# A change to a kernel

A Trainium2 kernel in raw Bass. Each change is traced through the code before it is run; then its result is given, and at the end why.

## The inputs

From the reference program:

~~~python
D_MODEL = 1024
BATCH = 1
SEQ = 256
DEPTH = 2
N_MIXERS = 2
N_HEADS = 16
HEAD_DIM = D_MODEL // N_HEADS
MOBA_BLOCK = 256
MOBA_TOPK = 3
Q_CHUNK = 128
POOL_WINDOWS = (2, 4, 8, 16)
N_POOL_GROUPS = len(POOL_WINDOWS)
POOL_GROUP_DIM = D_MODEL // N_POOL_GROUPS
D_FF = ((8 * D_MODEL // 3 + 127) // 128) * 128
N_ATTN_LAYERS = (DEPTH + N_MIXERS - 1) // N_MIXERS
N_POOL_LAYERS = DEPTH // N_MIXERS
EPS = 1e-6
NEG = -1e30
kernel_name = "hybrid_moba_pool_macaron"
_drawn_inputs = setup_inputs
def setup_inputs(seed: int = 0) -> dict:
    key = jax.random.key(seed)
    ks = jax.random.split(key, 11)
    f32 = jnp.float32
    x = jax.random.normal(ks[0], (BATCH, SEQ, D_MODEL), f32)
    ln_gains = 1.0 + 0.02 * jax.random.normal(ks[1], (DEPTH, 3, D_MODEL), f32)
    ffn_w_gate = jax.random.normal(ks[2], (DEPTH, 2, D_MODEL, D_FF), f32) * D_MODEL ** -0.5
    ffn_w_up = jax.random.normal(ks[3], (DEPTH, 2, D_MODEL, D_FF), f32) * D_MODEL ** -0.5
    ffn_w_down = jax.random.normal(ks[4], (DEPTH, 2, D_FF, D_MODEL), f32) * D_FF ** -0.5
    attn_w_qkv = jax.random.normal(ks[5], (N_ATTN_LAYERS, D_MODEL, 3 * D_MODEL), f32) * D_MODEL ** -0.5
    attn_w_o = jax.random.normal(ks[6], (N_ATTN_LAYERS, D_MODEL, D_MODEL), f32) * D_MODEL ** -0.5
    pool_w = jax.random.normal(ks[7], (N_POOL_LAYERS, N_POOL_GROUPS, POOL_GROUP_DIM, POOL_GROUP_DIM), f32) * POOL_GROUP_DIM ** -0.5
    pool_scale = 1.0 + 0.1 * jax.random.normal(ks[8], (N_POOL_LAYERS, D_MODEL), f32)
    final_gain = 1.0 + 0.02 * jax.random.normal(ks[9], (D_MODEL,), f32)
    return {"x": x, "ln_gains": ln_gains, "ffn_w_gate": ffn_w_gate, "ffn_w_up": ffn_w_up,
            "ffn_w_down": ffn_w_down, "attn_w_qkv": attn_w_qkv, "attn_w_o": attn_w_o,
            "pool_w": pool_w, "pool_scale": pool_scale, "final_gain": final_gain}
def setup_inputs(seed=0):
    import zlib
    import numpy as np
    out = dict(_drawn_inputs(seed))
    spreads = {}
    factors = {}
    for name, (base, spread) in spreads.items():
        noise = np.random.default_rng([zlib.crc32(name.encode()), seed]).standard_normal(out[name].shape)
        drawn = base * np.exp(spread * noise) if base else spread * noise
        out[name] = __import__('jax').numpy.asarray(drawn.astype(out[name].dtype))
    for name, factor in factors.items():
        out[name] = (out[name] * factor).astype(out[name].dtype)
    return out
~~~

## The kernel

This version passes the check below. Parts that the changes do not touch are left out, as marked.

~~~python
from contextlib import ExitStack
import concourse.bass as bass
from concourse import mybir
def build_trunk(nc, x_in, ln_gains, w_gate, w_up, w_down, w_qkv, w_o, pool_w, pool_scale, final_gain, out):
    f32 = mybir.dt.float32
    f32r = mybir.dt.float32r
    ALU = mybir.AluOpType
    ACT = mybir.ActivationFunctionType
    AX = mybir.AxisListType
    P = 128
    SEQ, D = x_in.shape[1], x_in.shape[2]
    F = w_gate.shape[3]
    DC = D // P
    FC = F // P
    TT = SEQ // P
    DB = DC // 2
    GW = 256
    GM = GW // P
    GROUPS = F // GW
    HD = 64
    HEADS = D // HD
    QH = GW // HD
    QUADS = HEADS // QH
    WINDOWS = (2, 4, 8, 16)
    NPG = len(WINDOWS)
    EPS = 1e-6
    NEG = -1e30
    ROWS = DC * GW
    RAW = 3
    FIRST = 3
    STEPS = ((0,), (1,), (2, 3), (4, 5), (6, 7))
    PAIRS = ((0, 1), (2, 3), (4, 5), (6, 7))
    SPL = 4
    EARLY = 6
    DOWN_CHUNKS = [min(DC, FC - c) for c in range(0, FC, DC)]
    OW = 512
    TK = ROWS // OW
    TOKEN_CHUNKS = [min(TK, FC - c) for c in range(0, FC, TK)]
    assert F % GW == 0 and SEQ == 2 * P and GM * D == ROWS and D == 2 * OW
    GU_TILES = 2 * GROUPS
    DOWN_TILES = DB * len(DOWN_CHUNKS)
    assert DOWN_TILES == 2 * len(TOKEN_CHUNKS)
    FFN_TILES = GU_TILES + DOWN_TILES
    ATT_TILES = 4 * QUADS
    COUNTS = 3 + 3 * NPG
    CONSTS = COUNTS + 1 + 5 + NPG * 3 * TT
    FFN0, ATT0, FFN1 = 0, FFN_TILES, FFN_TILES + ATT_TILES
# ... lines 48 to 50 left out
    TILES = FFN3 + FFN_TILES
    FFN_BASE = (FFN0, FFN1, FFN2, FFN3)
    FFN_NORM = (0, 2, 3, 5)
    NEXT_NORM = (1, 3, 4)
    FOLDS = (0, 1, 2, 3, 4, 5)
    FIRST_HALF = (0, 0, 1, 0)
    def gu_half(f, j):
        return 4 * ((j + FIRST_HALF[f]) % 2)
    def down_bank(f, d):
        return (gu_half(f, GROUPS) + d) % 8
    def first_pieces(n):
        return STEPS if n == 0 else PAIRS
    def step_of(k):
        return [s for s, ks in enumerate(STEPS) if k in ks][0]
    def step_tiles(s):
        return [(n, s if n == 0 else s - 1) for n in range(FIRST) if n == 0 or s]
    def stats_bank(norm):
        return {0: 7, 1: 4, 2: 7, 3: 3, 4: 4, 5: 7}[norm]
    ctx = ExitStack()
    with ctx:
        def sb(name, shape, dt=f32):
            return ctx.enter_context(nc.sbuf_tensor(name, shape, dt))
        def sem(name):
            return ctx.enter_context(nc.semaphore(name))
        raw = sb("raw", [P, RAW, ROWS])
        w_hi = sb("w_hi", [P, SPL, ROWS], f32r)
        w_lo = sb("w_lo", [P, SPL, ROWS], f32r)
        x = sb("x", [P, DC, SEQ])
        xg = sb("xg", [P, DC, 2, SEQ], f32r)
        xg_hi, xg_lo = xg[:, :, 0, :], xg[:, :, 1, :]
        h_all = sb("h_all", [P, FC, 2, SEQ], f32r)
        o_hi, o_lo = h_all[:, 0:DC, 0, :], h_all[:, 0:DC, 1, :]
        NORM_ROWS = 6 * DC
        gains_rows = sb("gains_rows", [NORM_ROWS, P])
        late_rows = sb("late_rows", [DC, P])
        gains = sb("gains", [P, 64])
        ident = sb("ident", [P, P])
        ones = sb("ones", [P, P])
        table = sb("table", [P, 2])
        sq_sum = sb("sq_sum", [P, SEQ])
        mean = sb("mean", [P, SEQ + TT])
        rms_sq = sb("rms_sq", [P, SEQ + TT])
        rstd = sb("rstd", [P, SEQ + TT])
        rstd_t = rstd[:, 0:SEQ]
        rstd_p = rstd[:, SEQ:SEQ + TT]
        half_rstd = sb("half_rstd", [P, SEQ])
        scratch = sb("scratch", [P, 4, GM * SEQ])
        g_sb, s_sb, u_sb, h_sb = [scratch[:, c, :].rearrange("p (m t) -> p m t", m=GM) for c in range(4)]
        q_sb, k_sb = [scratch[:, 2 * c:2 * c + 2, :].rearrange("p b (m t) -> p b m t", m=GM) for c in range(2)]
        pool_u = scratch[:, :, :].rearrange("p g (t e) -> p g t e", t=TT)
        v_sb = sb("v_sb", [P, 2, TT, GW])
        SC = 3 * P
# ... lines 103 to 117 left out
        psum = ctx.enter_context(nc.psum_tensor("psum", [P, 8, 2 * SEQ], f32))
        def bank(b):
            return psum[:, b, :]
        def acc_bank(b):
            return psum[:, b, :].rearrange("p (m t) -> p m t", m=2)
        def main_part(b, count):
            return psum[:, b:b + count, 0:SEQ]
        def corr_part(b, count):
            return psum[:, b:b + count, SEQ:2 * SEQ]
        def pool_acc(g, t):
            return psum[:, g // 2 + 2 * t, (g % 2) * GW:(g % 2 + 1) * GW]
        def token_acc(t, o):
            return psum[:, 4 + 2 * o + t, :]
        last_share = psum[:, 0, 0:GW]
        ACT_COLS = 3 * P
        def out_cols(t, a, b):
            return scratch[:, :, :].rearrange("p (t o) d -> p t (o d)", t=TT)[:, t, a:b]
        def x_acc(d):
            s = step_of(d)
            at = STEPS[s].index(d) * SEQ
            return psum[:, 6 + s % 2, at:at + SEQ]
        def y_acc(d):
            return psum[:, 4 + d // 2, (d % 2) * SEQ:(d % 2 + 1) * SEQ]
# ... lines 141 to 153 left out
        consts_built = sem("consts_built")
        hi_split = sem("hi_split")
        lo_split = sem("lo_split")
        tile_used = sem("tile_used")
# ... lines 158 to 166 left out
        h_lo_done = sem("h_lo_done")
        y_done = sem("y_done")
        y_sum = sem("y_sum")
        x_T = sem("x_T")
        wo_pair = sem("wo_pair")
        pool_pair = sem("pool_pair")
        pooled = sem("pooled")
        pool_product = sem("pool_product")
        x_done = sem("x_done")
        xg_hi_done = sem("xg_hi_done")
        xg_lo_done = sem("xg_lo_done")
        sq_done = sem("sq_done")
        sq_added = sem("sq_added")
        sq_sum_done = sem("sq_sum_done")
        stats_done = sem("stats_done")
        inv_mean_done = sem("inv_mean_done")
        root_done = sem("root_done")
        newton = sem("newton")
        rstd_done = sem("rstd_done")
        half_rstd_done = sem("half_rstd_done")
        gains_T = sem("gains_T")
        gains_done = sem("gains_done")
        qkv_scaled = sem("qkv_scaled")
        first_v = sem("first_v")
        qk_corr = sem("qk_corr")
        qk_sum = sem("qk_sum")
        score_done = sem("score_done")
        score_biased = sem("score_biased")
        max_done = sem("max_done")
        exp_done = sem("exp_done")
        inv_done = sem("inv_done")
        prob_done = sem("prob_done")
        probT_done = sem("probT_done")
        probT_copied = sem("probT_copied")
        pv_done = sem("pv_done")
        o_hi_done = sem("o_hi_done")
        o_lo_done = sem("o_lo_done")
        inv_cnt_done = sem("inv_cnt_done")
        pool_u_scaled = [sem(f"pool_u_scaled{t}") for t in range(TT)]
        last_but_one_squared = sem("last_but_one_squared")
        last_but_one_added = sem("last_but_one_added")
        gain_loaded = sem("gain_loaded")
        token_sum = sem("token_sum")
        token_half = sem("token_half")
        x_tok_T = sem("x_tok_T")
        x_tok_copied = sem("x_tok_copied")
        x_tok_done = sem("x_tok_done")
        token_squared = sem("token_squared")
        out_gained = sem("out_gained")
# ... lines 216 to 223 left out
        poolw_v = pool_w.rearrange("l g (m p) e -> l p g m e", p=P)
        def col_tile(ring, n):
            return ring[:, n % SPL, :].rearrange("p (k f) -> p k f", k=DC)
        def row_tile(ring, n):
            return ring[:, n % SPL, :].rearrange("p (m d) -> p m d", m=GM)
        def down_tile(f, pair, part):
            return FFN_BASE[f] + GU_TILES + len(DOWN_CHUNKS) * pair + part
        def token_tile(o, part):
            return FFN3 + GU_TILES + len(TOKEN_CHUNKS) * o + part
        def token_cols(ring, n, chunks):
            return ring[:, 0:chunks * OW].rearrange("p (s k f) -> p k s f", s=2, k=chunks)
        def tile_size(n):
            for f, n0 in enumerate(FFN_BASE):
                at = n - n0 - GU_TILES
                if 0 <= at < DOWN_TILES:
                    if f == 3:
                        return TOKEN_CHUNKS[at % len(TOKEN_CHUNKS)] * OW
                    return DOWN_CHUNKS[at % len(DOWN_CHUNKS)] * GW
            return ROWS
        def loads(n):
            return n // RAW + 1 + len([i for i in range(token_tile(0, 0), n + 1) if i % RAW == n % RAW])
        GAIN_COL = [0, DC, 2 * DC, 3 * DC, 4 * DC, 5 * DC]
        POOL_SCALE_COL = 6 * DC
        def gain(norm, d):
            return gains[:, GAIN_COL[norm] + d:GAIN_COL[norm] + d + 1]
        def head_bank(quad, hh):
            return (4, 5, 6, 7)[hh] if quad < QUADS - 1 else (1, 2, 0, 3)[hh]
        def o_bank(quad):
            return 3 if quad < QUADS - 1 else 1
        def v_acc(j, t):
            return psum[:, 0, t * GW:(t + 1) * GW] if j else psum[:, 6 + t, 0:GW]
        def qk_acc(s):
            return psum[:, 2 * s:2 * s + 2, :]
        def wait_y(eng, f, d):
            if d % 2 == 0:
                eng.wait_ge(y_done, DB * f + d // 2 + 1)
            else:
                eng.wait_ge(tile_used, down_tile(f, d // 2, len(DOWN_CHUNKS) - 1) + 1)
        def wait_pair(eng, norm, c):
            if norm == 2:
                if c < DB - 1:
                    eng.wait_ge(wo_pair, c + 1)
                else:
                    eng.wait_ge(tile_used, FFN1)
            else:
                if c < DB - 1:
                    eng.wait_ge(pool_pair, c + 1)
                else:
                    eng.wait_ge(pooled, 1)
        block = ctx.enter_context(nc.Block())
        @block.sync
        def _(sp):
            x_v = x_in[0].rearrange("(t p) d -> p t d", p=P)
            def load(n, dst_shape, src):
                if n >= RAW:
                    sp.wait_ge(lo_split, n - RAW + 1)
                dst = raw[:, n % RAW, 0:tile_size(n)]
                sp.dma_start(dst_shape(dst), src).then_inc(raw_loaded[n % RAW], 16)
            def cols(dst):
                return dst.rearrange("p (k f) -> p k f", f=GW)
            def rows(dst):
                return dst.rearrange("p (m d) -> p m d", m=GM)
# ... lines 286 to 342 left out
        def _(pool):
            built = [0]
            def step(ins):
                built[0] += 1
                ins.then_inc(consts_built, 1)
                pool.wait_ge(consts_built, built[0])
            step(pool.memset(ident[:, :], 0.0))
            step(pool.affine_select(out=ident[:, :], in_=ident[:, :], compare_op=ALU.not_equal, fill=1.0,
# ... lines 351 to 380 left out
        def _(pe):
            def weights(n):
                pe.wait_ge(lo_split, n + 1)
            def mm(out, stationary, moving, start=False, stop=False):
                return nc.tensor.matmul(out, stationary, moving, start=start, stop=stop, skip_group_check=True)
            def passes(out, hi, lo, rhi, rlo, start, stop):
                mm(out, hi, rhi, start=start)
                mm(out, hi, rlo)
                return mm(out, lo, rhi, stop=stop)
            def split_products(terms):
                for b, hi, lo, both, start, stop in terms:
                    mm(psum[:, b, :], hi, both.rearrange("p s t -> p (s t)"), start=start)
                for b, hi, lo, both, start, stop in terms:
                    last = mm(psum[:, b, SEQ:2 * SEQ], lo, both[:, 0, :], stop=stop)
                return last
            def statistics(norm):
                b = stats_bank(norm)
                pe.wait_ge(sq_sum_done, FOLDS.index(norm) + 1)
                if norm != 4:
                    last = mm(psum[:, b, 0:SEQ], ones[:, :], sq_sum[:, :], start=True, stop=True)
                for t in range(TT if norm in (1, 4) else 0):
                    last = mm(psum[:, b, SEQ + t:SEQ + t + 1], sq_sum[:, t * P:(t + 1) * P], ones[:, 0:1],
                              start=True, stop=True)
                last.then_inc(stats_done, 1)
            def residual_transposes():
                for t in range(TT):
                    for d in range(DC):
                        last = nc.tensor.transpose(psum[:, 2 * t + d // 4, (d % 4) * P:(d % 4 + 1) * P],
                                                   x[:, d, t * P:(t + 1) * P], ident[:, :])
                    last.then_inc(x_tok_T, 1)
            def ffn(f):
# ... lines 412 to 429 left out
                def gate_up(j):
                    for side, summed in enumerate((gate_sum, up_sum)):
                        weights(n0 + 2 * j + side)
                        if j >= 2:
                            pe.wait_ge(summed, g0 + j - 1)
                        elif side == 1:
                            pe.wait_ge(inv_mean_done, norm + 1)
                        column_chunks(j, side, range(DC))
# ... lines 438 to 473 left out
                def token_down_last():
# ... lines 475 to 478 left out
                    for s, out in enumerate((token_acc(1, 1)[:, 0:GW], last_share)):
                        if s == 1:
                            pe.wait_ge(x_tok_copied, 1)
                        for c in range(TOKEN_CHUNKS[part]):
# ... lines 483 to 485 left out
                            last = mm(out, h_all[:, k, 1, toks], hi[:, c, s, :], stop=(k == FC - 1))
                        last.then_inc(tile_used if s else token_half, 1)
                if f == 0:
                    for s in range(len(STEPS)):
# ... lines 490 to 543 left out
            def x_transposes(s):
                pe.wait_ge(x_loaded[s], 16)
                if s > 1:
                    pe.wait_ge(x_done, STEPS[s - 2][-1] + 1)
                for d in STEPS[s]:
                    for t in range(TT):
                        last = nc.tensor.transpose(x_acc(d)[:, t * P:(t + 1) * P], x_tok[:, t, d * P:(d + 1) * P],
                                                   ident[:, :])
                last.then_inc(x_T, 1)
            pe.wait_ge(consts_built, 2)
            def idle_transposes(count):
                for _ in range(count):
                    nc.tensor.transpose(psum[:, 2, 0:P], ident[:, :], ident[:, :])
# ... lines 557 to 563 left out
            idle_transposes(3)
            pe.wait_ge(consts_built, 3)
            pe.wait_ge(gains_done, 1)
            ffn(0)
            def column_product(n, banks, norm=None, stats_norm=None):
                hi, lo = col_tile(w_hi, n), col_tile(w_lo, n)
                for k in range(DC):
                    if norm is not None:
                        pe.wait_ge(xg_lo_done, norm * DC + k + 1)
                    if stats_norm is not None and k == DC // 2:
                        statistics(stats_norm)
                    last = split_products([(banks[m], hi[:, k, m * P:(m + 1) * P], lo[:, k, m * P:(m + 1) * P],
                                            xg[:, k], k == 0, k == DC - 1) for m in range(GM)])
                last.then_inc(tile_used, 1)
            def row_product(n, src_hi, src_lo, first=False, final=False, halfway=None):
                hi, lo = row_tile(w_hi, n), row_tile(w_lo, n)
                for d in range(DC):
                    if halfway and d == DC // 2:
                        halfway()
                    for m in range(GM):
                        cols = slice(d * P, (d + 1) * P)
                        last = passes(y_acc(d), hi[:, m, cols], lo[:, m, cols], src_hi[:, m, :], src_lo[:, m, :],
                                      start=(first and m == 0 and d % 2 == 0), stop=(final and m == GM - 1))
                    if final and d % 2 and d < DC - 1:
                        last.then_inc(wo_pair, 1)
                last.then_inc(tile_used, 1)
            def qkv_tile(j, s, norm=None, stats_norm=None):
                n = ATT0 + 3 * j + s
                weights(n)
                if s == 0:
                    if j:
                        pe.wait_ge(qkv_scaled, 3 * j)
                    else:
                        pe.wait_ge(x_done, DC + 6)
                elif s == 1:
                    if j > 1:
                        pe.wait_ge(o_lo_done, j - 1)
                elif j:
                    pe.wait_ge(qkv_scaled, 3 * j + 1)
                if s < 2:
                    column_product(n, (2 * s, 2 * s + 1), norm, stats_norm)
                    return
                hi, lo = col_tile(w_hi, n), col_tile(w_lo, n)
                for t in range(TT):
                    toks = slice(t * P, (t + 1) * P)
                    for k in range(DC):
                        out = v_acc(j, t)
                        mm(out, xg_hi[:, k, toks], hi[:, k, :], start=(k == 0))
                        mm(out, xg_hi[:, k, toks], lo[:, k, :])
                        last = mm(out, xg_lo[:, k, toks], hi[:, k, :], stop=(k == DC - 1))
                    if j == 0 and t == 0:
                        last.then_inc(first_v, 1)
                last.then_inc(tile_used, 1)
            def out_tile(j, halfway=None):
                n = ATT0 + 3 * QUADS + j
                weights(n)
                pe.wait_ge(o_lo_done, j + 1)
                chunks = slice(GM * j, GM * (j + 1))
                row_product(n, o_hi[:, chunks, :], o_lo[:, chunks, :], first=(j == 0), final=(j == QUADS - 1),
                            halfway=halfway)
            def head_rows(hh):
                return slice(HD * (hh % 2), HD * (hh % 2) + HD)
            def scores(j, half):
                heads = (2 * half, 2 * half + 1)
                if half == 0:
                    pe.wait_ge(qkv_scaled, 3 * j + 2)
                elif j == 0:
                    pe.wait_ge(qkv_scaled, 3)
                elif j == QUADS - 1:
                    pe.wait_ge(o_lo_done, j)
                    pe.wait_ge(qkv_scaled, 3 * QUADS)
                for hh in heads:
                    H = QH * j + hh
                    if H >= QH:
                        pe.wait_ge(probT_copied, H - QH + 1)
                for q, keys, cols in ((slice(0, P), slice(0, P), slice(0, P)),
                                      (slice(P, SEQ), slice(0, SEQ), slice(P, SC))):
                    for hh in heads:
                        last = mm(bank(head_bank(j, hh))[:, cols], q_sb[head_rows(hh), j % 2, half, q],
                                                k_sb[head_rows(hh), j % 2, half, keys], start=True, stop=True)
                last.then_inc(score_done, 2)
            def transposes(j, half):
                for hh in (2 * half, 2 * half + 1):
                    H = QH * j + hh
                    pe.wait_ge(prob_done, H + 1)
                    s = bank(head_bank(j, hh))
                    for b in range(3):
                        last = nc.tensor.transpose(s[:, b * P:(b + 1) * P], prob[:, hh, b * P:(b + 1) * P],
                                                   ident[:, :])
                    last.then_inc(probT_done, 1)
            def values(j, half):
                heads = (2 * half, 2 * half + 1)
                pe.wait_ge(probT_copied, QH * j + heads[1] + 1)
                if half == 0:
                    pe.wait_ge(qkv_scaled, 3 * (j + 1))
                    if j:
                        pe.wait_ge(o_lo_done, j)
                    if j < QUADS - 1:
                        pe.wait_ge(qkv_scaled, 3 * (j + 1) + 2)
                for t, toks, cols in ((0, slice(0, SEQ), slice(0, SEQ)), (1, slice(P, SEQ), slice(SEQ, SC))):
                    for hh in heads:
# ... lines 665 to 673 left out
                def between(s):
                    if j < QUADS - 1:
                        qkv_tile(j + 1, s)
                    else:
                        out_tile(s)
# ... lines 679 to 703 left out
            for g in range(NPG):
                pe.wait_ge(xg_lo_done, 4 * DC + GM * (g + 1))
                for t in range(TT):
                    toks = slice(t * P, (t + 1) * P)
                    for m in range(GM):
# ... lines 709 to 714 left out
                        last = mm(out, xg_lo[:, k, toks], whi[:, g, m, :], stop=(m == GM - 1))
                last.then_inc(pool_product if g < NPG - 1 else tile_used, 1)
            pe.wait_ge(inv_mean_done, 5)
            pe.wait_ge(consts_built, CONSTS)
            for d in range(DC):
                g, m = d // GM, d % GM
# ... lines 721 to 731 left out
        def _(act):
            def split_hi(n):
                if n >= TILES:
                    return
                act.wait_ge(raw_loaded[n % RAW], 16 * loads(n))
                if n >= SPL:
                    act.wait_ge(tile_used, n - SPL + 1)
                size = tile_size(n)
                nc.scalar.activation(w_hi[:, n % SPL, 0:size], raw[:, n % RAW, 0:size], ACT.Copy).then_inc(hi_split, 1)
            def round_chunk(norm, d):
                if norm == 0:
                    act.wait_ge(x_T, step_of(d) + 1)
                    src = x_acc(d)
                else:
                    act.wait_ge(x_done, DC * norm + d + 1)
                    src = x[:, d, :]
                nc.scalar.activation(xg_hi[:, d, :], src, ACT.Copy, scale=gain(norm, d)).then_inc(xg_hi_done, 1)
            def square_x(norm, c):
                act.wait_ge(x_done, DC * norm + 2 * c + 2)
                pair = slice(2 * c, 2 * c + 2)
                nc.scalar.activation(sq[:, pair, :], x[:, pair, :], ACT.Square).then_inc(sq_done, 1)
            def root(norm, r=rstd_t):
                act.wait_ge(inv_mean_done, norm + 1)
                nc.scalar.activation(r[:, :], r[:, :], ACT.Sqrt).then_inc(root_done, 1)
            def copy_gate(f, j):
                act.wait_ge(tile_used, FFN_BASE[f] + 2 * j + 1)
                nc.scalar.activation(g_sb, corr_part(gu_half(f, j), GM), ACT.Copy).then_inc(gate_corr, 1)
            def gate_up(f):
                n0, g0 = FFN_BASE[f], f * GROUPS
                for j in range(GROUPS):
# ... lines 762 to 768 left out
                    nc.scalar.activation(s_sb, g_sb, ACT.Silu).then_inc(silu_done, 1)
                    act.wait_ge(tile_used, n0 + 2 * j + 2)
                    nc.scalar.activation(u_sb, corr_part(b + GM, GM), ACT.Copy).then_inc(up_corr, 1)
                    if f or j:
                        split_hi(n0 + 2 * j + 1 + SPL)
                    act.wait_ge(h_done, g0 + j + 1)
                    nc.scalar.activation(h_all[:, GM * j:GM * (j + 1), 0, :], h_sb, ACT.Copy).then_inc(h_hi_done, 1)
            def load_root():
                nc.scalar.activation(table[:, 1:2], table[:, 0:1], ACT.Sqrt)
# ... lines 778 to 799 left out
            def token_down():
# ... lines 801 to 804 left out
                for t in range(TT):
                    act.wait_ge(x_tok_T, t + 1)
                    nc.scalar.activation(x_tok[:, t, :], psum[:, 2 * t:2 * t + 2, :].rearrange("p b c -> p (b c)"),
                                         ACT.Copy).then_inc(x_tok_copied, 1)
                for i in range(2, len(TOKEN_CHUNKS)):
                    split_hi(n + i + SPL)
                for o in range(2):
                    for t in range(TT):
# ... lines 813 to 827 left out
                        if o == 1:
                            root(6 + t, rstd_p[:, t:t + 1])
                            act.wait_ge(rstd_done, 7 + t)
                            act.wait_ge(out_gained, t + 1)
                            ours = out_cols(t, 0, ACT_COLS)
                            nc.scalar.activation(ours, ours, ACT.Copy,
                                                 scale=rstd_p[:, t:t + 1]).then_inc(out_scaled_act, 1)
                            act.wait_ge(out_scaled_act, t + 1)
                            act.wait_ge(out_scaled_dve, 2 * t + 2)
# ... lines 837 to 840 left out
            def mixer_boundary(norm, n):
                for c in range(DB):
                    round_chunk(norm, 2 * c)
                    round_chunk(norm, 2 * c + 1)
                    square_x(norm, c)
# ... lines 846 to 851 left out
            for s, chunks in enumerate(STEPS):
# ... lines 853 to 855 left out
                for n, i in step_tiles(s):
# ... lines 857 to 859 left out
                    nc.scalar.activation(w_hi[:, n, piece], raw[:, n, piece],
                                         ACT.Copy).then_inc(hi_split if final else first_hi[n], 1)
                    if n == 0 and s > 1:
                        for d in chunks:
# ... lines 864 to 867 left out
            for half in range(2):
# ... lines 869 to 873 left out
                nc.scalar.activation(w_hi[:, FIRST, part], raw[:, FIRST % RAW, part],
                                     ACT.Copy).then_inc(hi_split if half else half_hi, 1)
            copy_gate(0, 0)
            split_hi(SPL)
            root(0)
            gate_up(0)
            down(0)
            root(1, rstd)
            def exps(H):
                b, hh = H % 2, H % QH
                act.wait_ge(max_done, H + 1)
                nc.scalar.activation(prob[:, hh, 0:P], score[:, b, 0:P], ACT.Exp, bias=neg_max[:, b, 0:1],
                                     accum_out=row_sum[:, b, 0:1])
                nc.scalar.activation(prob[:, hh, P:SC], score[:, b, P:SC], ACT.Exp, bias=neg_max[:, b, 1:2],
                                     accum_out=row_sum[:, b, 1:2]).then_inc(exp_done, 1)
            def copy_probT(j, hh):
                H = QH * j + hh
                act.wait_ge(probT_done, H + 1)
                nc.scalar.activation(probT[:, hh, :], bank(head_bank(j, hh))[:, 0:SC],
                                     ACT.Copy).then_inc(probT_copied, 1)
            def copy_corrections(j, s):
                act.wait_ge(tile_used, ATT0 + 3 * j + s + 1)
                nc.scalar.activation((q_sb, k_sb)[s][:, j % 2], qk_acc(s)[:, :, SEQ:2 * SEQ],
                                     ACT.Copy).then_inc(qk_corr, 1)
            copy_corrections(0, 0)
            copy_corrections(0, 1)
            split_hi(ATT0 + SPL)
            split_hi(ATT0 + 1 + SPL)
            for j in range(QUADS):
                if j < QUADS - 1:
                    for hh in range(QH):
                        exps(QH * j + hh)
                    for s in range(2):
                        split_hi(ATT0 + 3 * j + 2 + s + SPL)
                        copy_corrections(j + 1, s)
                    for hh in range(QH):
                        copy_probT(j, hh)
                else:
                    for half in range(2):
                        heads = (2 * half, 2 * half + 1)
                        for hh in heads:
                            exps(QH * j + hh)
                        split_hi(ATT0 + 3 * j + 2 + half + SPL)
                        for hh in heads:
                            copy_probT(j, hh)
                split_hi(ATT0 + 3 * j + 4 + SPL)
                act.wait_ge(pv_done, QH * (j + 1))
                nc.scalar.activation(o_hi[:, GM * j:GM * (j + 1), :], acc_bank(o_bank(j)),
                                     ACT.Copy).then_inc(o_hi_done, 1)
            split_hi(ATT0 + ATT_TILES - 2 + SPL)
            mixer_boundary(2, FFN1)
            split_hi(ATT0 + ATT_TILES - 1 + SPL)
            root(2)
            gate_up(1)
            down(1)
            root(3)
            gate_up(2)
            down(2)
            root(4, rstd_p)
            act.wait_ge(rstd_done, 5)
            for g in range(NPG):
                if g < NPG // 2:
                    act.wait_ge(pool_product, NPG // 2)
                else:
                    act.wait_ge(tile_used, POOL0 + 1)
                nc.scalar.activation(pool_u[:, g, 0, :], pool_acc(g, 0), ACT.Copy,
                                     scale=rstd_p[:, 0:1]).then_inc(pool_u_scaled[0], 1)
            mixer_boundary(5, FFN3)
            split_hi(POOL0 - 1 + SPL)
            split_hi(POOL0 + SPL)
# ... lines 944 to 948 left out
        def _(dve):
            def split_lo(n):
                if n >= TILES:
                    return
                dve.wait_ge(hi_split, n + 1)
                size = tile_size(n)
                nc.vector.tensor_tensor(w_lo[:, n % SPL, 0:size], raw[:, n % RAW, 0:size],
                                        w_hi[:, n % SPL, 0:size].bitcast(f32), ALU.subtract).then_inc(lo_split, 1)
            def rest_chunk(norm, d):
                dve.wait_ge(xg_hi_done, norm * DC + (d if norm else STEPS[step_of(d)][-1]) + 1)
                if norm == 0:
                    dve.wait_ge(x_T, step_of(d) + 1)
                    src = x_acc(d)
                else:
                    dve.wait_ge(x_done, norm * DC + d + 1)
                    src = x[:, d, :]
                nc.vector.scalar_tensor_tensor(out=xg_lo[:, d, :], in0=src, scalar=gain(norm, d),
                                               in1=xg_hi[:, d, :].bitcast(f32),
                                               op0=ALU.mult, op1=ALU.subtract).then_inc(xg_lo_done, 1)
            def add_squares(norm, c):
                dve.wait_ge(sq_done, norm * DB + c + 1)
                if c > 1:
                    dve.wait_ge(sq_added, FOLDS.index(norm) * (DB - 1) + c - 1)
                nc.vector.tensor_tensor(sq[:, 0:2, :], sq[:, 0:2, :], sq[:, 2 * c:2 * c + 2, :],
                                        ALU.add).then_inc(sq_added, 1)
            def fold_squares(norm):
                dve.wait_ge(sq_added, (FOLDS.index(norm) + 1) * (DB - 1))
                nc.vector.tensor_tensor(sq_sum[:, :], sq[:, 0, :], sq[:, 1, :], ALU.add).then_inc(sq_sum_done, 1)
            steps = [0]
            def newton_step(ins):
                steps[0] += 1
                ins.then_inc(newton, 1)
                dve.wait_ge(newton, steps[0])
            def inverse_mean(norm, cols=slice(0, SEQ), between=None):
                dve.wait_ge(stats_done, norm + 1)
                newton_step(nc.vector.tensor_scalar(mean[:, cols], psum[:, stats_bank(norm), cols], 1.0 / D, EPS,
                                                    ALU.mult, ALU.add))
                if between:
                    between()
                nc.vector.reciprocal(rstd[:, cols], mean[:, cols]).then_inc(inv_mean_done, 1)
            def refine_rstd(norm, cols=slice(0, SEQ)):
                r, m, rr = rstd[:, cols], mean[:, cols], rms_sq[:, cols]
                dve.wait_ge(root_done, norm + 1)
                newton_step(nc.vector.tensor_tensor(rr, r, r, ALU.mult))
                newton_step(nc.vector.scalar_tensor_tensor(out=rr, in0=rr, scalar=-0.5, in1=m,
                                                           op0=ALU.mult, op1=ALU.mult))
                nc.vector.scalar_tensor_tensor(out=r, in0=rr, scalar=1.5, in1=r,
                                               op0=ALU.add, op1=ALU.mult).then_inc(rstd_done, 1)
                dve.wait_ge(rstd_done, norm + 1)
            rstd_m = rstd_t.unsqueeze(1).broadcast_to([P, GM, SEQ])
            half_rstd_m = half_rstd[:, :].unsqueeze(1).broadcast_to([P, GM, SEQ])
            def add_gate(f, j):
                dve.wait_ge(gate_corr, f * GROUPS + j + 1)
                nc.vector.tensor_tensor(g_sb, main_part(gu_half(f, j), GM), g_sb, ALU.add).then_inc(gate_sum, 1)
            def gate_up(f):
                n0, g0 = FFN_BASE[f], f * GROUPS
                nc.vector.tensor_scalar(half_rstd[:, :], rstd_t, 0.5, None, ALU.mult).then_inc(half_rstd_done, 1)
                for j in range(GROUPS):
                    b = gu_half(f, j)
                    if f or j:
                        add_gate(f, j)
                    dve.wait_ge(gate_sum, g0 + j + 1)
                    nc.vector.tensor_tensor(g_sb, g_sb, rstd_m, ALU.mult).then_inc(gate_scaled, 1)
                    split_lo(n0 + 2 * j + SPL if f or j else SPL + 1)
                    dve.wait_ge(up_corr, g0 + j + 1)
                    nc.vector.tensor_tensor(u_sb, main_part(b + GM, GM), u_sb, ALU.add).then_inc(up_sum, 1)
                    dve.wait_ge(up_sum, g0 + j + 1)
                    dve.wait_ge(half_rstd_done, f + 1)
                    nc.vector.tensor_tensor(u_sb, u_sb, half_rstd_m, ALU.mult).then_inc(up_scaled, 1)
                    dve.wait_ge(up_scaled, g0 + j + 1)
                    dve.wait_ge(silu_done, g0 + j + 1)
                    nc.vector.tensor_tensor(h_sb, s_sb, u_sb, ALU.mult).then_inc(h_done, 1)
                    if f or j:
                        split_lo(n0 + 2 * j + 1 + SPL)
# ... lines 1023 to 1026 left out
            def add_y(f, d):
                both = psum[:, down_bank(f, d), :]
                wait_y(dve, f, d)
                nc.vector.tensor_tensor(x[:, d, :], both[:, SEQ:2 * SEQ], x[:, d, :], ALU.add).then_inc(y_sum, 1)
                dve.wait_ge(y_sum, DC * f + d + 1)
                nc.vector.tensor_tensor(x[:, d, :], both[:, 0:SEQ], x[:, d, :], ALU.add).then_inc(x_done, 1)
            def down(f):
                norm = NEXT_NORM[f]
                for pair in range(DB):
# ... lines 1036 to 1039 left out
                    if f == 2 and pair == DB - 1:
                        dve.wait_ge(sq_added, FOLDS.index(4) * (DB - 1) + DB - 2)
                        nc.vector.tensor_tensor(sq_sum[:, :], sq[:, 0, :], sq[:, 1, :], ALU.add).then_inc(sq_added, 1)
                    else:
                        split_lo(n + 1 + SPL)
# ... lines 1045 to 1067 left out
            def add_token_sums(o, t):
# ... lines 1069 to 1080 left out
                if o == 1 and t == TT - 1:
                    dve.wait_ge(tile_used, TILES)
                    nc.vector.tensor_tensor(xs[:, GW:OW], last_share, xs[:, GW:OW], ALU.add).then_inc(x_tok_done, 1)
                    width = GW
                apply_gain(t, o * OW, width)
            def apply_gain(t, at, width):
                nc.vector.scalar_tensor_tensor(out=out_cols(t, at, at + width), in0=x_tok[:, t, at:at + width],
                                               scalar=D ** 0.5, in1=gain_row[:, at:at + width], op0=ALU.mult,
                                               op1=ALU.mult).then_inc(out_gained, 1)
            def token_rstd(t):
                dve.wait_ge(token_squared, TT + t + 1)
                m = mean[:, SEQ + t:SEQ + t + 1]
                newton_step(nc.vector.scalar_tensor_tensor(out=m, in0=token_sums[:, t, 0:1], scalar=D * EPS,
                                                           in1=token_sums[:, t, 1:2], op0=ALU.add, op1=ALU.add))
                if t == TT - 1:
                    dve.wait_ge(token_squared, 2 * TT + 1)
                    newton_step(nc.vector.tensor_tensor(m, m, token_sums[:, t, 2:3], ALU.add))
                nc.vector.reciprocal(rstd_p[:, t:t + 1], m).then_inc(inv_mean_done, 1)
                if t == TT - 1:
                    apply_gain(t, OW + GW, GW)
                refine_rstd(6 + t, slice(SEQ + t, SEQ + t + 1))
            def token_down():
# ... lines 1103 to 1109 left out
                for t in range(TT):
                    add_token_sums(1, t)
                    token_rstd(t)
                    for ours in (out_cols(t, OW, D), out_cols(t, ACT_COLS, OW)):
                        nc.vector.tensor_scalar(ours, ours, rstd_p[:, t:t + 1], None,
                                                ALU.mult).then_inc(out_scaled_dve, 1)
            def split_lo_ahead(n, half):
                dve.wait_ge(hi_split, n + 1)
                part = slice(half * ROWS // 2, (half + 1) * ROWS // 2)
                nc.vector.tensor_tensor(w_lo[:, n % SPL, part], raw[:, n % RAW, part], w_hi[:, n % SPL, part].bitcast(f32),
                                        ALU.subtract).then_inc(lo_split if half else up_half, 1)
            def mixer_boundary(norm, scalar, per_chunk=False, split_ahead=None):
                for c in range(DB + 1):
                    if c < DB:
# ... lines 1124 to 1131 left out
                        else:
                            ins = nc.vector.scalar_tensor_tensor(out=xs, in0=pair, scalar=scalar, in1=xs,
                                                                 op0=ALU.mult, op1=ALU.add)
                        ins.then_inc(x_done, 2)
                    if c:
                        rest_chunk(norm, 2 * c - 2)
# ... lines 1138 to 1143 left out
            dve.wait_ge(gains_T, 1)
            nc.vector.tensor_copy(gains[:, 0:NORM_ROWS], psum[:, 0, 0:NORM_ROWS]).then_inc(gains_done, 1)
            dve.wait_ge(gains_done, 1)
            for s, chunks in enumerate(STEPS):
# ... lines 1148 to 1170 left out
            def split_lo_half(half):
                if half:
                    dve.wait_ge(hi_split, FIRST + 1)
                else:
                    dve.wait_ge(half_hi, 1)
                part = slice(half * ROWS // 2, (half + 1) * ROWS // 2)
                nc.vector.tensor_tensor(w_lo[:, FIRST, part], raw[:, FIRST % RAW, part],
                                        w_hi[:, FIRST, part].bitcast(f32),
                                        ALU.subtract).then_inc(lo_split if half else half_lo, 1)
            split_lo_half(0)
            dve.wait_ge(late_T, 1)
            nc.vector.tensor_copy(gains[:, NORM_ROWS:NORM_ROWS + DC], psum[:, stats_bank(0), SEQ:SEQ + DC]).then_inc(gains_done, 1)
            inverse_mean(0, between=lambda: split_lo_half(1))
            add_gate(0, 0)
            split_lo(SPL)
            refine_rstd(0)
            gate_up(0)
            dve.wait_ge(consts_built, COUNTS)
            nc.vector.reciprocal(count[:, :, :], count[:, :, :]).then_inc(inv_cnt_done, 1)
            down(0)
            inverse_mean(1, slice(0, SEQ + TT))
            refine_rstd(1, slice(0, SEQ + TT))
            def qkv_scale(j, s):
                if s < 2:
                    done = 2 * j + s + 1
                    qk = (q_sb, k_sb)[s][:, j % 2]
                    dve.wait_ge(qk_corr, done)
                    nc.vector.tensor_tensor(qk, qk_acc(s)[:, :, 0:SEQ], qk, ALU.add).then_inc(qk_sum, 1)
                    dve.wait_ge(qk_sum, done)
                if s == 0:
                    ins = nc.vector.scalar_tensor_tensor(out=qk, in0=qk, scalar=HD ** -0.5, in1=rstd_m,
                                                         op0=ALU.mult, op1=ALU.mult)
                elif s == 1:
                    ins = nc.vector.tensor_tensor(qk, qk, rstd_m, ALU.mult)
                else:
                    for t in range(TT):
                        if j == 0 and t == 0:
                            dve.wait_ge(first_v, 1)
                        else:
                            dve.wait_ge(tile_used, ATT0 + 3 * j + s + 1)
                        ins = nc.vector.tensor_scalar(v_sb[:, j % 2, t, :], v_acc(j, t),
                                                      rstd_p[:, t:t + 1], None, ALU.mult)
                ins.then_inc(qkv_scaled, 1)
            def bias_and_max(j, hh):
                H = QH * j + hh
                b = H % 2
                slope = 2.0 ** (-8.0 * (H + 1) / HEADS)
                dve.wait_ge(score_done, H + 1)
                nc.vector.scalar_tensor_tensor(out=score[:, b, :], in0=dist[:, :], scalar=-slope,
                                               in1=bank(head_bank(j, hh))[:, 0:SC], op0=ALU.mult,
                                               op1=ALU.add).then_inc(score_biased, 1)
                dve.wait_ge(score_biased, H + 1)
                nc.vector.tensor_reduce(neg_max[:, b, 0:1], score[:, b, 0:P], AX.X, ALU.max, negate=True)
                nc.vector.tensor_reduce(neg_max[:, b, 1:2], score[:, b, P:SC], AX.X, ALU.max,
                                        negate=True).then_inc(max_done, 1)
            def normalise(H):
                b, hh = H % 2, H % QH
                dve.wait_ge(exp_done, H + 1)
                nc.vector.reciprocal(row_inv[:, b, :], row_sum[:, b, :]).then_inc(inv_done, 1)
                dve.wait_ge(inv_done, H + 1)
                nc.vector.tensor_scalar(prob[:, hh, 0:P], prob[:, hh, 0:P], row_inv[:, b, 0:1], None, ALU.mult)
                nc.vector.tensor_scalar(prob[:, hh, P:SC], prob[:, hh, P:SC], row_inv[:, b, 1:2], None,
                                        ALU.mult).then_inc(prob_done, 1)
            dve.wait_ge(consts_built, CONSTS)
            qkv_scale(0, 0)
            qkv_scale(0, 1)
# ... lines 1237 to 1286 left out
            for g in range(NPG):
# ... lines 1288 to 1291 left out
                else:
                    dve.wait_ge(tile_used, POOL0 + 1)
                nc.vector.tensor_scalar(pool_u[:, g, 1, :], pool_acc(g, 1), rstd_p[:, 1:2], None,
                                        ALU.mult).then_inc(pool_u_scaled[1], 1)
            dve.wait_ge(gains_done, 2)
            mixer_boundary(5, lambda d: gains[:, POOL_SCALE_COL + d:POOL_SCALE_COL + d + 1], per_chunk=True,
# ... lines 1298 to 1304 left out
_INS = ["x", "ln_gains", "ffn_w_gate", "ffn_w_up", "ffn_w_down", "attn_w_qkv", "attn_w_o", "pool_w", "pool_scale",
        "final_gain"]
def kernel(**inputs):
# ... lines 1308 to 1312 left out
    for name in _INS:
        a = np.ascontiguousarray(inputs[name])
        arrays[f"in_{name}_dram"] = a
        args.append(nc.dram_tensor(f"in_{name}_dram", a.shape, mybir.dt.from_np(a.dtype), kind="ExternalInput").ap())
    shape = inputs["x"].shape
    out = nc.dram_tensor("out_dram", shape, mybir.dt.float32, kind="ExternalOutput").ap()
# ... lines 1319 to 1322 left out
~~~

## The check

Each version is built for the chip and then run in the instruction-level simulator with its race detector on. The run must end, and the outputs must be finite and agree with the reference within bounds. A version can fail by a data race, a semaphore race, a deadlock, NaN or inf, wrong values, a read of memory that it has not written, or a refusal by the build. The simulator fills memory that was never written with NaN and refuses most reads of bytes that still belong to an earlier tile. The race detector takes semaphore waits and drains, with what follows from them, as order. Queue order serves between TensorE's matmuls and transposes, except in the row-tile case below; on another engine it does not order a compute instruction's write after an earlier compute instruction's read, whatever the distance. It also counts as data races, when nothing orders them, two engines on one PSUM bank and 32-partition quadrant, reads included; two matmuls from different row tiles of one tiling mode into one bank and quadrant; and two Pool instructions in which different Q7 cores both read or both write the same 16 partitions, the cores being counted from each operand's start partition. A wait on an engine's compute instruction covers its earlier compute instructions. Most reads of SBUF or PSUM bytes last written under another tensor's name are refused, padding included.

## Change 1, to the kernel above

~~~diff
--- before.py
+++ after.py
@@ -73,8 +73,8 @@
         def sem(name):
             return ctx.enter_context(nc.semaphore(name))
         raw = sb("raw", [P, RAW, ROWS])
-        w_hi = sb("w_hi", [P, SPL, ROWS], f32r)
-        w_lo = sb("w_lo", [P, SPL, ROWS], f32r)
+        w_parts = sb("w_parts", [P, 2, SPL, ROWS], f32r)
+        w_hi, w_lo = w_parts[:, 0], w_parts[:, 1]
         x = sb("x", [P, DC, SEQ])
         xg = sb("xg", [P, DC, 2, SEQ], f32r)
         xg_hi, xg_lo = xg[:, :, 0, :], xg[:, :, 1, :]
@@ -188,6 +188,7 @@
         gains_done = sem("gains_done")
         qkv_scaled = sem("qkv_scaled")
         first_v = sem("first_v")
+        v_corr = sem("v_corr")
         qk_corr = sem("qk_corr")
         qk_sum = sem("qk_sum")
         score_done = sem("score_done")
@@ -251,7 +252,7 @@
         def o_bank(quad):
             return 3 if quad < QUADS - 1 else 1
         def v_acc(j, t):
-            return psum[:, 0, t * GW:(t + 1) * GW] if j else psum[:, 6 + t, 0:GW]
+            return psum[:, (0 if j else 6) + t, :]
         def qk_acc(s):
             return psum[:, 2 * s:2 * s + 2, :]
         def wait_y(eng, f, d):
@@ -603,14 +604,16 @@
                 if s < 2:
                     column_product(n, (2 * s, 2 * s + 1), norm, stats_norm)
                     return
-                hi, lo = col_tile(w_hi, n), col_tile(w_lo, n)
+                hi = col_tile(w_hi, n)
+                both = w_parts[:, :, n % SPL, :].rearrange("p s (k f) -> p s k f", k=DC)
                 for t in range(TT):
                     toks = slice(t * P, (t + 1) * P)
-                    for k in range(DC):
-                        out = v_acc(j, t)
-                        mm(out, xg_hi[:, k, toks], hi[:, k, :], start=(k == 0))
-                        mm(out, xg_hi[:, k, toks], lo[:, k, :])
-                        last = mm(out, xg_lo[:, k, toks], hi[:, k, :], stop=(k == DC - 1))
+                    for k0 in range(0, DC, 2):
+                        for k in (k0, k0 + 1):
+                            mm(v_acc(j, t).rearrange("p (s f) -> p s f", s=2), xg_hi[:, k, toks], both[:, :, k, :],
+                               start=(k == 0))
+                        for k in (k0, k0 + 1):
+                            last = mm(v_acc(j, t)[:, GW:2 * GW], xg_lo[:, k, toks], hi[:, k, :], stop=(k == DC - 1))
                     if j == 0 and t == 0:
                         last.then_inc(first_v, 1)
                 last.then_inc(tile_used, 1)
@@ -895,9 +898,20 @@
                 act.wait_ge(tile_used, ATT0 + 3 * j + s + 1)
                 nc.scalar.activation((q_sb, k_sb)[s][:, j % 2], qk_acc(s)[:, :, SEQ:2 * SEQ],
                                      ACT.Copy).then_inc(qk_corr, 1)
+            def scale_v_corrections(j):
+                act.wait_ge(consts_built, CONSTS)
+                act.wait_ge(rstd_done, 2)
+                for t in range(TT):
+                    if j == 0 and t == 0:
+                        act.wait_ge(first_v, 1)
+                    else:
+                        act.wait_ge(tile_used, ATT0 + 3 * j + 3)
+                    nc.scalar.activation(v_sb[:, j % 2, t, :], v_acc(j, t)[:, GW:2 * GW], ACT.Copy,
+                                         scale=rstd_p[:, t:t + 1]).then_inc(v_corr, 1)
             copy_corrections(0, 0)
             copy_corrections(0, 1)
             split_hi(ATT0 + SPL)
+            scale_v_corrections(0)
             split_hi(ATT0 + 1 + SPL)
             for j in range(QUADS):
                 if j < QUADS - 1:
@@ -916,6 +930,8 @@
                         split_hi(ATT0 + 3 * j + 2 + half + SPL)
                         for hh in heads:
                             copy_probT(j, hh)
+                if j < QUADS - 1:
+                    scale_v_corrections(j + 1)
                 split_hi(ATT0 + 3 * j + 4 + SPL)
                 act.wait_ge(pv_done, QH * (j + 1))
                 nc.scalar.activation(o_hi[:, GM * j:GM * (j + 1), :], acc_bank(o_bank(j)),
@@ -1204,12 +1220,10 @@
                     ins = nc.vector.tensor_tensor(qk, qk, rstd_m, ALU.mult)
                 else:
                     for t in range(TT):
-                        if j == 0 and t == 0:
-                            dve.wait_ge(first_v, 1)
-                        else:
-                            dve.wait_ge(tile_used, ATT0 + 3 * j + s + 1)
-                        ins = nc.vector.tensor_scalar(v_sb[:, j % 2, t, :], v_acc(j, t),
-                                                      rstd_p[:, t:t + 1], None, ALU.mult)
+                        dve.wait_ge(v_corr, TT * j + t + 1)
+                        ins = nc.vector.scalar_tensor_tensor(out=v_sb[:, j % 2, t, :], in0=v_acc(j, t)[:, 0:GW],
+                                                             scalar=rstd_p[:, t:t + 1], in1=v_sb[:, j % 2, t, :],
+                                                             op0=ALU.mult, op1=ALU.add)
                 ins.then_inc(qkv_scaled, 1)
             def bias_and_max(j, hh):
                 H = QH * j + hh
~~~

### Trace

1. The hunks, in order.
 - `w_hi`, `w_lo` become halves of one `w_parts` [P,2,SPL,ROWS]. The bytes are unchanged.
 - A new semaphore `v_corr` is added.
 - `v_acc(j,t)` becomes a full bank: 6+t for j=0, t (0 or 1) for j≥1. It was bank 0 only, two halves, for j≥1.
 - `qkv_tile` s==2 issues a 512-column product against `both`, then an xg_lo·hi product into columns 256:512.
 - ACT gains `scale_v_corrections(j)`, which writes `v_sb[:, j%2, t]`. It is called once for j=0, and for j+1 inside the quad loop.
 - DVE `qkv_scale` s==2 waits on `v_corr`, then adds the scaled main half into `v_sb`.

2. Constants: D=1024 gives DC=8. F = 22·128 = 2816, so GROUPS=11. HEADS=16, QH=4, QUADS=4, TT=2. Each of w_hi and w_lo held 4·2048·4 = 32 KiB per partition and the joint tensor holds 64 KiB, so there is no growth.

3. Is the new moving operand legal? `w_parts[:, :, n % SPL, :]` viewed as p s k f and taken at k has shape [P,2,256], 512 columns. The output `v_acc(j, t).rearrange("p (s f) -> p s f", s=2)` is the same 512 fp32 of one bank, which meets the one-bank limit of the Trainium skill's PSUM page. The partition comes from dim 0. `weights(n)` waits `lo_split` n+1, and DVE issues that split after `hi_split` n+1, so both halves are written. Legal.

4. Does the accumulation hold? At k=0, `start=True` clears the bank's bits and writes all 512 columns. k=1 adds to all of them. Then xg_lo·hi for k=0,1 adds into 256:512, and so on to k=7. Columns 0:256 hold hi·hi; columns 256:512 hold hi·lo + lo·hi. The last stop has no bearing on the bits. ACT scales the second half by `rstd_p`, DVE adds the first half scaled by the same column: the same sum as before, in another order. Values are right provided the bank is left alone.

5. Trip j=0: banks 6 and 7, whole. Down banks of f=0 are (4+d)%8, so banks 6 and 7 are d=2,3. Tile s=0 waits `x_done, DC + 6`, which covers d=0..5. Those banks are drained. `scores(0, 1)` writes banks 6,7 after `qkv_scaled, 3`, the V scaling. `scores(0, 0)` uses 4,5. No clash.

6. Do ACT and DVE meet in one V bank? ACT reads bank t, increments `v_corr`; DVE reads bank t after `v_corr` ≥ 2j+t+1. ACT may then read t=1 while DVE reads t=0, in different banks. For j=0,t=0 ACT starts at `first_v` on bank 6 while PE fills bank 7. Ordered. The in-place DVE read of `v_sb` also follows that wait.

7. Does ACT overwrite `v_sb` still in use? Slot j%2 was last read by `values(j-2)`. Its order against V(j) lies in the left-out PE loop, but the printed `o_hi` copy of quad j-2 waits `pv_done, QH * (j - 1)` on ACT before `scale_v_corrections(j)`, one trip later. For j=2: ACT's trip 0 waits pv_done 4, trip 1 calls `scale_v_corrections(2)`. That closes the reuse.

8. Can the new ACT waits stall? `scale_v_corrections(0)` needs `rstd_done` 2, from `refine_rstd(1, ...)` before any qkv scaling on DVE, and `consts_built`, from Pool. V(j+1) is tile ATT0+3j+5; by then ACT has split up to ATT0+3j+3+4, so its weights are not held by ACT. V(j+1) waits only `qkv_scaled, 3 * j + 4`, the q scaling, whose corrections ACT has already copied. No cycle is seen; DVE's order in the left-out block is not printed.

9. Middle trips, V(1) and V(2) in banks 0 and 1. Before V(j) the q tile of j occupied banks 0,1; V waits `qkv_scaled, 3 * j + 1`, after both ACT's and DVE's reads of q. The next q tile waits `qkv_scaled, 3 * j` of its own j, meaning V of the previous quad is drained. Scores of these quads are in 4..7, output in bank 3. Bank 1 is clear.

10. Last trip, j=3. V(3) now fills bank 0 (t=0) and bank 1 (t=1). `head_bank(3, hh)` is (1, 2, 0, 3). `scores(3, 0)` therefore writes heads 0 and 1 into banks 1 and 2. Its waits are `qkv_scaled, 3 * j + 2` = 11, and `probT_copied` 9 and 10. The count of `qkv_scaled` runs q(3)=10, k(3)=11, V(3)=12. So 11 says nothing of V(3). The wait for 12 stands only under `elif j == QUADS - 1`, the half==1 branch, guarding banks 0 and 3. Formerly V(3) was in bank 0 alone, so that sufficed.

11. Which way round do PE issue V(3) and `scores(3, 0)`? That is in left-out lines. If V(3) comes first, scores write bank 1 with start=True while ACT reads `v_acc(3, 1)[:, GW:2 * GW]` and DVE later reads `[:, 0:GW]`; queue order orders only the two PE writes. If scores come first, V(3) waits just `qkv_scaled` 10, then overwrites bank 1 while DVE's `bias_and_max(3, 0)` reads it. Could `values(2, 0)` help? It waits `qkv_scaled` 9 and 11, never 12. ACT's `copy_probT` waits for quad 2 all precede `scale_v_corrections(3)` on ACT, so they do not cover it either. No printed line orders either arrangement.

12. Weighing: the layout, accumulation, ACT/DVE handover and reuse of `v_sb` close. The bank 1 overlap of last-quad V with last-quad head 0 does not. The forecast is an unordered PE write against an ACT or DVE access in PSUM bank 1 at quad 3, flagged as a data race before wrong values could be compared. With V(3) issued first, an unseen wait for 12 ahead of `scores(3, 0)` would save it, but the explicit half-1 wait makes one unlikely.

Verdict before the run: it fails with a data race (chance of passing: 7 in 100).

### Result

The version failed with a data race.

~~~text
PsumBankConflict: PSUM bank conflict (core 0): Activation READ(psum) and the earlier PE WRITE(psum) both use PSUM bank 1, partitions 0-31, and nothing orders them: the earlier instruction is PE instruction #1560 and engine Activation is only synchronized with PE instructions through #1551.
Prior Instruction I-2241 :  PE Matmult wait:S[probT_copied]>=10 out=[dt.float32@psum_set+512:[[4096, 128], [1, 128]]] in=[dt.float32@scratch_set+1536:[[2048, 64], [1, 128]], dt.float32@scratch_set+512:[[2048, 64], [1, 128]]] start_tensor_calc=True stop_tensor_calc=True tile_size=(64, 128) tile_position=(0, 0) 
Current Instruction I-6339 : ACT Activation wait:S[tile_used]>=46 out=[dt.float32@v_sb_set+768:[[1024, 128], [1, 256]]] in=[dt.float32@psum_set+768:[[4096, 128], [1, 256]], 0, dt.float32@rstd_set+257:[[258, 128], [1, 1]], 0] func=ActivationFunctionType.Copy  update:S[v_corr]++1
~~~

## Trying a fix

Step 10's bank 1 overlap is the fault, in step 11's V-first order: PE #1560 is head 12's score write; the ACT read waits `tile_used` 46, V(3), and is synchronized through #1551. The repair must hold `scores(3, 0)` until `qkv_scaled` 12, covering ACT and DVE reads.

~~~diff
--- before.py
+++ after.py
@@ -630,5 +630,5 @@
                 heads = (2 * half, 2 * half + 1)
                 if half == 0:
-                    pe.wait_ge(qkv_scaled, 3 * j + 2)
+                    pe.wait_ge(qkv_scaled, 3 * j + (3 if j == QUADS - 1 else 2))
                 elif j == 0:
                     pe.wait_ge(qkv_scaled, 3)
~~~

Count 12 follows DVE's last V(3) read, and DVE waits `v_corr` 8 behind both ACT reads, so bank 1 is drained before head 12 writes it. ACT's earlier `probT_done` 12 wait shows the quad 2 transposes end by #1551, so they cannot close a cycle. The remaining risk is a deadlock if left-out DVE lines place `bias_and_max(3, 0)`, or the last `o_lo` step with `values(2, 1)` still pending, ahead of `qkv_scale(3, 2)`. Chance of passing: 77 in 100.

The patched version passed the check.

The pass confirms that the wait for 12 orders the bank 1 accesses and that the left-out DVE order allows no deadlock; the patched version was not run on a chip. The patch cures the fault. It gives up the overlap of `scores(3, 0)` with the V(3) scaling and holds head 13 too, whose bank 2 had no need of it. The wait for 12 in `scores(3, 1)` now repeats an earlier one and could go.

## Why change 1 failed

The deciding rule is that two engines may use one PSUM bank and quadrant only in order; the check states it, as does the Trainium skill's PSUM page. Before the change V(3) lay wholly in bank 0, guarded by the wait for 12 in `scores(3, 1)`. A run on a chip could go wrong: the scores can overwrite V sums still to be read, and a collision raises an error there.

The trace in hindsight. The forecast was right, and step 10 decided it. Step 10 is false in "The wait for 12 stands only under `elif j == QUADS - 1`": `values(3, 0)` also waits `qkv_scaled, 3 * (j + 1)` = 12, but it comes after `scores(3, 0)`, since it also waits for the `probT_copied` counts of heads 0 and 1 of quad 3. Step 8 is false in "V(j+1) waits only `qkv_scaled, 3 * j + 4`": `weights(n)` also waits `lo_split`. Step 11 is false in the same way where it says that V(3) "waits just `qkv_scaled` 10". Steps 8 and 11 rested on left-out order. The failing run settles step 11's doubt in favour of V(3) first; the DVE access named there was not the one reported.

To carry over. When an accumulator grows into another PSUM bank, recheck every later user of that bank on every trip, the special-cased ones included, and check that the semaphore count it waits for includes the new reader's drain, here 12 and not 11.
